# A change to a kernel

A Trainium2 kernel in raw Bass. Each change is traced through the code before it is run; then its result is given, and at the end why.

## The inputs

From the reference program:

~~~python
D_MODEL = 1024
BATCH = 1
SEQ = 128
DEPTH = 2
DEC_BATCH = 1
DEC_SEQ = 128
PAST_LEN = 128
GRID_W = 64
HEAD_DIM = 64
ROPE_THETA = 10000.0
ROPE_FREQS = HEAD_DIM // 4
Q_BLOCK = 128
RMS_EPS = 1e-6
N_EVEN = (DEPTH + 1) // 2
N_ODD = DEPTH // 2
A_Q_HEADS = 8
A_KV_HEADS = 2
A_GROUP = A_Q_HEADS // A_KV_HEADS
B_HEADS = 4
B_V_DIM = 2 * HEAD_DIM
A_Q_W = A_Q_HEADS * HEAD_DIM
A_KV_W = A_KV_HEADS * HEAD_DIM
B_QK_W = B_HEADS * 2 * HEAD_DIM
B_V_W = B_HEADS * B_V_DIM
AB_IN = A_Q_W + 2 * A_KV_W + 2 * B_QK_W + B_V_W
AB_OUT = A_Q_W + B_V_W
AB_SPLITS = (A_Q_W, A_Q_W + A_KV_W, A_Q_W + 2 * A_KV_W, A_Q_W + 2 * A_KV_W + B_QK_W,
             A_Q_W + 2 * A_KV_W + 2 * B_QK_W)
C_HEADS = 16
C_WIDTH = C_HEADS * HEAD_DIM
NA_ROWS = 8
NA_COLS = 16
N_EXPERTS = 16
N_GROUPS = 4
EXPERTS_PER_GROUP = N_EXPERTS // N_GROUPS
TOP_K = 2
D_EXPERT = 1024
kernel_name = 'hybrid_diffusion_prefix_step'
F32 = jnp.float32
~~~

The reference program's inputs, by name, type and shape:

~~~text
x_prompt: float32 [1, 128, 1024]
x_sample: float32 [1, 128, 1024]
cache_a_k: float32 [1, 1, 128, 2, 64]
cache_a_v: float32 [1, 1, 128, 2, 64]
cache_b_k: float32 [1, 1, 128, 4, 2, 64]
cache_b_v: float32 [1, 1, 128, 4, 128]
cache_c_k: float32 [1, 1, 128, 16, 64]
cache_c_v: float32 [1, 1, 128, 16, 64]
c: float32 [1, 1024]
c_ctx: float32 [1024]
w_mod: float32 [2, 1024, 6144]
b_mod: float32 [2, 6144]
norm_mix: float32 [2, 1024]
norm_ffn: float32 [2, 1024]
w_in_ab: float32 [1, 1024, 2304]
w_out_ab: float32 [1, 1024, 1024]
a_q_norm: float32 [1, 64]
a_k_norm: float32 [1, 64]
b_q_norm: float32 [1, 64]
b_k_norm: float32 [1, 64]
lam_q1: float32 [1, 64]
lam_k1: float32 [1, 64]
lam_q2: float32 [1, 64]
lam_k2: float32 [1, 64]
b_subln: float32 [1, 128]
w_in_c: float32 [1, 1024, 3072]
w_out_c: float32 [1, 1024, 1024]
c_q_norm: float32 [1, 64]
c_k_norm: float32 [1, 64]
c_rpb: float32 [1, 16, 15, 31]
w_router: float32 [1024, 16]
b_router: float32 [16]
w_gate: float32 [2, 16, 1024, 1024]
w_up: float32 [2, 16, 1024, 1024]
w_down: float32 [2, 16, 1024, 1024]
~~~

## The kernel

This version passes the check below. Parts that the changes do not touch are left out, as marked.

~~~python
import numpy as np
import concourse.bass as bass
from concourse import mybir
from contextlib import ExitStack
F32 = mybir.dt.float32
I32 = mybir.dt.int32
ALU = mybir.AluOpType
ACT = mybir.ActivationFunctionType
AX = mybir.AxisListType
D = 1024
P = 128
DC = D // P
TT = 2
LAYERS = 2
HD = 64
# ... lines 16 to 21 left out
NE, NG, EG = 16, 4, 4
# ... lines 23 to 25 left out
UC = 512
SLOTS = 6
CAP = 64
ROUNDS_MAX = TT * P // CAP
PAIRS = NE // 2
MOE_UNITS = 12
# ... lines 32 to 37 stand in the diff
                  ("upper", P), ("ones", P), ("iota", CAP), ("selg", 8),
                  ("neg", P), ("low4", 16), ("cos", HD), ("ssin", HD), ("thr", ROUNDS_MAX - 1),
                  ("before", ROUNDS_MAX * NE)):
    CONST[_name] = (_at, _n)
    _at += _n
# ... lines 43 to 47 left out
        at, n = CONST[name]
# ... lines 49 to 64 left out
    for half, pos in enumerate((np.arange(P) // GRID_W, np.arange(P) % GRID_W)):
# ... lines 66 to 144 left out
def released(l):
    order = [("mod", 0, 0, k) for k in range(4)] if l == 0 else [("mod", 1, 1, 0)]
# ... lines 147 to 197 left out
def build(nc, a):
    ctx = ExitStack()
    with ctx:
        def sb(name, shape, dt=F32):
            return ctx.enter_context(nc.sbuf_tensor(name, shape, dt))
        def sem(name):
            return ctx.enter_context(nc.semaphore(name))
        ring = [sb(f"ring{i}", [P, DC, UC]) for i in range(SLOTS)]
        flat = [r[:, :, :].rearrange("p c n -> p (c n)") for r in ring]
# ... lines 207 to 210 left out
        work = sb("work", [P, 15360])
        const = sb("const", [P, NCONST])
        gates = sb("gates", [P, LAYERS, UC])
        gbuf = sb("gbuf", [P, 4, UC])
        tmp = sb("tmp", [P, 2, UC])
# ... lines 216 to 251 left out
        bank = [ctx.enter_context(nc.psum_tensor(f"bank{i}", [P, 512], F32)) for i in range(8)]
# ... lines 253 to 268 left out
        def xn(kind, t):
            if kind:
                return tmp[:, :, :].rearrange("p u n -> p (u n)")
            return work[:, 11264 + D * t:11264 + D * (t + 1)]
        def oT(l, t, c, n=1):
            at = 3072 * t + P * c + (2304 - 4 * P if l == 0 and c >= 4 else 0)
            return work[:, at:at + n * P]
        ahead = [work[:, at:at + 4 * D].rearrange("p (c n) -> p c n", c=4) for at in (7168, 3072)]
        def kept_rows(e, c, j):
            if e == 0:
                at = (1024, 2048, 14080, 0)[c] + UC * j
                return spare[:, UC * j:UC * (j + 1)] if c == 3 else work[:, at:at + UC]
            return (gbuf[:, 2 + j, :], gbuf[:, j, :], tmp[:, j, :], (early, m4)[j][:, :])[c]
        y = work[:, 1024:3072].rearrange("p (t d) -> p t d", t=2)
        hT_flat = hT[:, :, :].rearrange("p c n -> p (c n)")
        hgT = hT_flat[:, 0:1024].rearrange("p (c s) -> p c s", c=8)
        hidT = hT_flat[:, 1024:2048].rearrange("p (c s) -> p c s", c=8)
# ... lines 286 to 291 stand in the diff
        gpick = work[:, 13568:13824].rearrange("p (t s) -> p t s", t=2)
        GT = work[:, 13824:14080].rearrange("p (t q) -> p t q", t=2)
        filled = sem("bank_filled")
        emptied = {"act": sem("bank_emptied_act"), "dve": sem("bank_emptied_dve")}
        last_mod = [sem(f"last_first_mod_loaded{r}") for r in range(2)]
# ... lines 297 to 303 stand in the diff
        ld_x = [sem(f"ld_x{t}") for t in range(TT)]
        ld_cache = [sem(f"ld_cache{l}") for l in range(LAYERS)]
        ld_bias = sem("ld_bias")
        turns = sem("turns")
        out_kv = [sem(f"out_kv{l}") for l in range(LAYERS)]
        out_y = sem("out_y")
        cleared = sem("cleared")
        sig_ready, cond_ready, lam_dot, lam_exp, lam_ready = (
            sem(n) for n in ("sig_ready", "cond_ready", "lam_dot", "lam_exp", "lam_ready"))
        gate_spread = [sem(f"gate_spread{t}") for t in range(TT)]
        gates_out = sem("gates_out")
        gate_rows = nc.dram_tensor("gate_rows", (LAYERS, TT, D), F32, kind="Internal").ap()
        copies, bias_copied = nc.dram_tensor("bias_copies", (16, 3, 64, 32), F32, kind="Internal").ap(), sem("bias_copied")
        mod_used, mod_emptied, mod_ready, gates_taken = (
            sem(n) for n in ("mod_used", "mod_emptied", "mod_ready", "gates_taken"))
        half_squares = sem("half_squares")
        power_asked, power_taken = sem("power_asked"), sem("power_taken")
        ssq_ready, xn_ready, x_ready = sem("ssq_ready"), sem("xn_ready"), sem("x_ready")
        copied, squares, normed, bias_masked = sem("qkv_copied"), sem("squares"), sem("qk_normed"), sem("bias_masked")
        max_ready, shared, o_ready = (sem(n) for n in ("max_ready", "probs_shared", "o_ready"))
        prompt_scored = sem("prompt_scored")
        router_scaled = sem("router_scaled")
        logit_max, mask_ready, rounds_ready = (sem(n) for n in ("logit_max", "mask_ready", "rounds_ready"))
# ... lines 327 to 333 stand in the diff
        powers = {}
        for l in range(LAYERS):
            n = SQUARED[l] // HD
            powers["norm", l, 0, 1], powers["norm", l, 0, 0] = ss[:, 1:2], ss[:, 0:1]
            powers["qk", l, 1], powers["qk", l, 0] = hss[:, 32:32 + n], hss[:, 0:n]
            if l == 0:
                powers["sub", 0, 1], powers["sub", 0, 0] = hss[:, 32:36], hss[:, 32:36]
            powers["norm", l, 1, 1], powers["norm", l, 1, 0] = ss[:, 1:2], ss[:, 0:1]
        jobs = [j for j in psum_jobs() if j]
        number = {name: k for k, (name, _) in enumerate(jobs)}
# ... lines 344 to 348 left out
        one, other = ("modT", 0, 0), ("hT", 0, 0, 1, 1)
# ... lines 350 to 371 left out
        def moe_slot(l, k):
            return MOE_RING[l][k % SLOTS]
# ... lines 374 to 379 left out
        def used(n, k):
            if isinstance(n, int):
                return SLOTS + OUTSIDE + ring_turn(n, k) + 1
            return n * MOE_UNITS + (SLOTS + k + 1)
        def fill(name):
            return number[name] + 1
# ... lines 386 to 389 left out
        def read_at(unit):
            if unit[0] == "mod":
                l, group, k = unit[1:]
                return mod_used, mods_used[unit]
            kind, l, u = unit
            return filled, fill({"in": ("qkv", l, u, 0), "out": ("wo", l, u, 0)}[kind])
        def emptied_by(name):
            return emptied[engine_of[name]], done_at[name]
        def bank_of(name):
            return bank[1 + number[name] % 7]
        w_in = [a["w_in_ab"][0], a["w_in_c"][0]]
        w_out = [a["w_out_ab"][0], a["w_out_c"][0]]
        def unit_cols(u):
            kind, l, i = u
            return min(UC, QKV_COLS[l] - i * UC) if kind == "in" else UC
        def unit_src(u):
            kind, l, i = u
            w = {"in": w_in[l], "out": w_out[l]}[kind]
            order = "(c p) n -> p c n" if kind == "out" else "(p c) n -> p c n"
            return w[:, i * UC:i * UC + unit_cols(u)].rearrange(order, p=P)
# ... lines 410 to 415 left out
        def _(sp):
            def load(g):
                u, slot = units[g], dense_slot(g)
                if u[0] == "mod":
                    l, group, k = u[1:]
                    src = a["w_mod"][l].rearrange("(p r) n -> p r n", r=8)[:, 2 * k:2 * k + 2, GC * group:GC * (group + 1)]
                    sp.dma_start(rows2[slot][:, :, :], src).then_inc(dense_ld[slot], 16)
                else:
                    sp.dma_start(ring[slot][:, :, 0:unit_cols(u)], unit_src(u)).then_inc(dense_ld[slot], 16)
            def experts(l):
                def load(k, at, to, loaded):
                    w, half = [(a["w_gate"], 0), (a["w_gate"], 1), (a["w_up"], 0), (a["w_up"], 1),
                               (a["w_down"], 0), (a["w_down"], 1)][k // 2]
                    flat_w = w[l].rearrange("e k n -> (e k n)")[bass.ds(at, D * D)]
                    order = "(h p r) -> h p r" if k >= 8 else "(p h r) -> h p r"
                    sp.dma_start(to, flat_w.rearrange(order, h=2, p=P)[half]).then_inc(loaded, 16)
                def load_in_turn(k, at, wait):
                    slot = moe_slot(l, k - OUTSIDE)
                    sp.wait_ge(moe_used[l], wait)
                    sp.sem_inc(turns, 1)
                    load(k, at, flat[slot], moe_ld[l][slot])
                def load_early(n, k):
                    o = ring_turn(n, k)
                    slot = moe_slot(l, o)
                    sp.wait_ge(moe_used[l], OUTSIDE + o + 1)
                    load(k, (2 * n + k % 2) * D * D, flat[slot], moe_ld[l][slot])
                def units_of(n, i):
                    at = [sp.snap(i * (2 * D * D) + e * D * D) for e in range(2)]
                    for k in range(MOE_UNITS):
# ... lines 445 to 461 stand in the diff
                    load(k, (k % 2) * D * D, flat[slot], moe_ld[l][slot])
                def load_ahead(e):
                    load(SLOTS + e, e * D * D, ahead[e].rearrange("p c n -> p (c n)"), ahead_ld[l][e])
                def load_kept(e, c, j=None):
                    src = a["w_down"][l].rearrange("e k n -> (e k n)")[e * D * D:(e + 1) * D * D].rearrange("(h p r) -> h p r", h=2, p=P)[0]
                    for half in (0, 1) if j is None else (j,):
                        at = D * c + UC * half
                        sp.dma_start(kept_rows(e, c, half), src[:, at:at + UC]).then_inc(M[l][f"kept_loaded{e}"], 16)
# ... lines 470 to 497 left out
                sp.wait_ge(filled, fill(("modT", 1, 2 * l)))
# ... lines 499 to 510 left out
                more = sp.value_load(rounds[0:1, 0:1], min_val=0, max_val=ROUNDS_MAX - 1)
# ... lines 512 to 519 left out
            for g in range(N0):
                if g >= SLOTS:
                    sp.wait_ge(*room_for(g))
                if g == 3:
                    sp.dma_start(x[:, 1, :], a["x_sample"][0]).then_inc(ld_x[1], 16)
                    for r in range(2):
                        src = a["w_mod"][0].rearrange("(p r) n -> p r n", r=8)[:, 6 + r, 0:GC]
# ... lines 527 to 533 left out
            more = experts(0)
# ... lines 535 to 541 left out
            for t, name in ((1, "y_sample"), (0, "y_prompt")):
                for u in range(2):
                    cols = slice(u * UC, (u + 1) * UC)
# ... lines 545 to 548 left out
        def _(pool):
# ... lines 550 to 563 left out
            for name in ("cache_a_k", "cache_a_v", "cache_b_k", "cache_b_v"):
                src = a[name][0, 0]
                src = src.rearrange("k h s d -> k (h s d)") if len(src.shape) == 4 else src.rearrange("k h d -> k (h d)")
# ... lines 567 to 580 left out
            for d in range(3):
                src = bass.AP(rpb.tensor, rpb.offset + (d + 6) * 31, [[15 * 31, 16], [0, 64], [1, 32]])
# ... lines 583 to 594 left out
            for l in range(LAYERS):
                if l == 1:
# ... lines 597 to 602 left out
                    for r in range(2):
                        for r2 in range(2):
                            src = bass.AP(copies.tensor, copies.offset + (r2 - r + 1) * 64 * 32 + 15, [[31, 64], [3 * 64 * 32, 16], [1, 64]])
# ... lines 606 to 626 left out
        def _(pe):
            order = iter(range(len(jobs)))
# ... lines 629 to 634 left out
            def arrived(u):
                g = unit_no[u]
                slot = dense_slot(g)
# ... lines 638 to 644 left out
            def mod(l, group, k):
                halves = (l, group, k) == (0, 0, 3)
                w = rows2[3 if halves else arrived(("mod", l, group, k))]
                if k == 0 and 3 * l + group:
                    pe.wait_ge(mod_emptied, 3 * l + group)
                for r in range(2):
                    if halves:
                        if r == 1:
                            norm(0, 0, 1)
                            keep_busy(3, bank[7])
                        pe.wait_ge(last_mod[r], 16)
                    for j in range(4):
                        rows, cols = slice(32 * j, 32 * j + 32), w[:, r, :]
                        if 2 * group + j // 2 in (2, 5):
                            out, cols = sums_bank[rows, :], cols[:, UC * j:UC * (j + 1)]
                        else:
                            out = sums_bank[rows, :].rearrange("m (p c) -> m p c", c=4)
                            cols = cols[:, D * (j // 2):D * (j // 2 + 1)].rearrange("p (q c) -> p q c", c=8)[:, :, 4 * (j % 2):4 * (j % 2) + 4]
                        ins = pe.matmul(out, cond[:, 2 * k + r, :], cols, start=(k, r) == (0, 0), stop=(k, r) == (3, 1),
                                        tile_position=(0, 32 * j))
                ins.then_inc(mod_used, 1)
# ... lines 666 to 673 left out
            def norm(l, kind, t):
                pe.wait_ge(xn_ready, 4 * l + 2 * kind + 2 - t)
                for h in range(2):
                    transposes(("hT", l, kind, t, h), [channels(xn(kind, t), 4 * h + i) for i in range(4)])
# ... lines 678 to 718 left out
            def scores(l, j):
# ... lines 720 to 724 left out
                banks = [bank_free(("S", l, t, b, e)) for e in range(2)]
# ... lines 726 to 742 left out
            def values(l, j):
# ... lines 744 to 758 left out
                elif l == 0:
                    for kc in range(1 + t):
                        for e in range(2):
                            ins = pe.matmul(ob[64 * e:64 * e + 64, 0:2 * P], keys(kc, 640 + HD * b, 128 + HD * b, HD),
                                            pt[:, 4 * kc + 2 * e:4 * kc + 2 * e + 2, :], start=kc == 0, stop=kc == t,
                                            tile_position=(0, 64 * e))
                else:
                    for i in range(2):
                        for kc in range(1 + t):
                            for e in range(2):
                                at = HD * (4 * b + 2 * i + e)
                                ins = pe.matmul(ob[64 * e:64 * e + 64, i * P:(i + 1) * P], keys(kc, 2 * C_W + at, C_W + at, HD),
                                                pt[:, 4 * kc + 2 * e + i, :], start=kc == 0, stop=kc == t,
                                                tile_position=(0, 64 * e))
# ... lines 773 to 838 left out
            def experts(l):
# ... lines 840 to 851 left out
                def scatter(n):
                    for h in range(2):
                        pe.wait_ge(m[f"yd{h}_ready"], n)
# ... lines 855 to 857 left out
                def product(n, k, banks, lhs, ready, half_done=None):
                    early = isinstance(n, int)
                    turn_of = ring_turn(n, k) if early else k - OUTSIDE
                    kept = turn_of is None
                    apart = kept and (n, k) == (0, SLOTS + 2)
                    slots = [0, 0] if kept else [moe_slot(l, turn_of + e) for e in range(2)]
                    h = k // 2 % 2
                    for e in range(2):
                        if apart:
                            pe.wait_ge(m[f"kept_loaded{e}"], 128)
                        elif kept:
                            pe.wait_ge(ahead_ld[l][e], 16 * (n + 1))
                        else:
                            pe.wait_ge(moe_ld[l][slots[e]], (0 if early else 32 * n) + 16 * (1 + turn_of // SLOTS))
                    def weights(e, c, j):
                        if apart:
                            return kept_rows(e, c, j)
                        return (ahead[e] if kept else rows4[slots[e]])[:, c, j * UC:(j + 1) * UC]
                    pe.wait_ge(ready, 2 * n + 1 + h)
                    for j in range(2):
                        if (k, j) == (0, 1):
                            pe.wait_ge(ready, 2 * n + 2)
                        for c in range(4):
                            for e in range(2):
                                ins = pe.matmul(bank[banks[j]][64 * e:64 * e + 64, :], lhs[:, 4 * h + c, 64 * e:64 * e + 64],
                                                weights(e, c, j),
                                                start=(h, c) == (0, 0), stop=(h, c) == (1, 3), tile_position=(0, 64 * e))
                                if (j, c) == (1, 3) and not kept:
                                    ins.then_inc(moe_used[l], 1)
                        if early and (n, k, j) == (0, SLOTS, 1):
# ... lines 888 to 909 stand in the diff
                        i = 4 + 2 * u + t
                        pe.matmul(bank[4 + 2 * t + u][:, :], K("selg")[:, i:i + 1].to_broadcast([P, P]), gates[:, l, :],
                                  start=True, stop=True).then_inc(m["gates_spread"], 1)
# ... lines 913 to 921 stand in the diff
                    for c in range(4):
                        ins = pe.transpose(bank[4 + h][:, c * P:(c + 1) * P], quarter(hid, h, c), K("ident"))
                    ins.then_inc(m["ht_done"], 1)
                last = number["modT", 1, 0] if l == 0 else number["pos", 1]
                before, behind = ([jobs[k][0] for k in range(last - 6, last + 1) if (bank_of(jobs[k][0]) is bank[1]) == first] for first in (True, False))
# ... lines 927 to 930 left out
                pe.sem_inc(moe_used[l], SLOTS + OUTSIDE)
                def pair(n, final=False):
                    product(n, 0, (0, 1), hgT, m["hg_ready"])
                    if not (isinstance(n, int) and n == 0):
                        scatter(n)
                    pe.wait_ge(m["gates_picked"], n + 1)
                    for t in range(TT):
# ... lines 938 to 962 stand in the diff
                    keep_busy(5)
                gather(0, first=True)
                for name in behind:
                    pe.wait_ge(*emptied_by(name))
                pair(0)
                pair(1)
                pe.wait_ge(rounds_ready, l + 1)
                more = pe.value_load(rounds[0:1, 0:1], min_val=0, max_val=ROUNDS_MAX - 1)
                with pe.Fori(2, more * PAIRS + (PAIRS - 1)) as n:
                    pair(n)
                pair(more * PAIRS + (PAIRS - 1), final=True)
                last_scatter(more * PAIRS + PAIRS)
                return more
            pe.wait_ge(ld_first, 16)
            pe.wait_ge(ld_vec, 80)
            for name, rows in ((("vecT",), vecs), (("bT",), bvec)):
                n, b = rows.shape[0], bank_free(name)
                for c in range(DC):
                    ins = pe.transpose(b[:, c * n:(c + 1) * n], channels(rows, c), K("ident")[0:n, 0:n])
                ins.then_inc(filled, 1)
            pe.wait_ge(cond_ready, 1)
            for k in range(4):
                mod(0, 0, k)
            for l in range(LAYERS):
                if l == 1:
                    mod(1, 1, 0)
                    pe.wait_ge(M[0]["y_added"], more * (4 * PAIRS) + (4 * PAIRS + 4))
                else:
                    mod_transposed(0, 0)
                if l == 1:
                    norm(1, 0, 1)
                meanwhile(l, "front")
                attention(l)
                more = experts(l)
        @block.scalar
        def _(act):
            for row, src in ((0, a["c_ctx"]), (1, a["c"]), (2, a["norm_mix"]), (4, a["norm_ffn"])):
                n = 2 if row >= 2 else 1
                src = src.rearrange("(r p) -> r p", p=D) if len(src.shape) == 1 else src
                act.dma_start(vecs[row:row + n, :], src).then_inc(ld_vec, 16)
            act.dma_start(bvec, a["b_mod"].rearrange("l (r p) -> (l r) p", p=D)).then_inc(ld_vec, 16)
            act.dma_start(const[:, 0:NFIRST], a["tables"][:, 0:NFIRST]).then_inc(ld_first, 16)
            def mod(l, group):
                g = 3 * l + group
                act.wait_ge(mod_used, 4 * g + 4)
                if g:
                    act.wait_ge(filled, fill(("modT",) + divmod(g - 1, 3)))
                    act.wait_ge(gates_taken, 2 * l + max(group - 1, 0))
                act.activation(m4[:, :], sums_bank[:, :], ACT.Copy).then_inc(mod_emptied, 1)
            def norm(l, kind, t):
                done = 4 * (2 * l + kind)
                if halved(l, kind, t):
                    for u in range(2):
                        act.wait_ge(x_ready, done - 1 - 2 * t + u)
                        at = t + 4 * u
                        act.activation(xn(kind, t)[:, u * UC:(u + 1) * UC], x[:, t, u * UC:(u + 1) * UC], ACT.Square,
                                       accum_out=ss[:, at:at + 1]).then_inc(half_squares if u == 0 else ssq_ready, 1)
                    return
                act.wait_ge(*((ld_x[t], 16) if done == 0 else (x_ready, done - 2 * t)))
                act.activation(xn(kind, t), x[:, t, :], ACT.Square, accum_out=ss[:, t:t + 1]).then_inc(ssq_ready, 1)
            def modulate(l, kind, t):
                act.wait_ge(mod_ready, 2 * l + kind + 1)
                name = ("hT", l, kind, t, 0)
                act.wait_ge(filled, fill(name))
                for c in range(8 if (kind, t) == (1, 0) else 4):
                    if c == 4:
                        ins.then_inc(emptied["act"], 1)
                        name = ("hT", l, 1, 0, 1)
                        act.wait_ge(filled, fill(name))
                    ins = act.activation(hT[:, c, t * P:(t + 1) * P], bank_of(name)[:, c % 4 * P:(c % 4 + 1) * P], ACT.Identity,
                                         bias=modc[:, l, 2 * kind, t, c:c + 1], scale=modc[:, l, 2 * kind + 1, t, c:c + 1])
                ins.then_inc(emptied["act"], 1)
            def rows_transposed(l):
                name = ("xT", l, 0)
                act.wait_ge(filled, fill(name))
                act.activation(hT[:, 0:4, 0:P], bank_of(name)[:, :].rearrange("p (c q) -> p c q", c=4), ACT.Copy).then_inc(emptied["act"], 1)
# ... lines 1039 to 1060 left out
            def heads_transposed(l, t):
                own = P * t
                for i in range(2 + K_JOBS[l, t]):
                    name = ("T", l, t, i)
                    act.wait_ge(filled, fill(name))
                    src = bank_of(name)[:, :].rearrange("p (c q) -> p c q", c=4)
# ... lines 1067 to 1132 left out
            def experts(l):
                m = M[l]
                def gathered(n):
                    for h in range(2):
                        act.wait_ge(m["gathered"], 2 * n + h + 1)
                        act.activation(hgT[:, 4 * h:4 * h + 4, :], bank[h][:, :].rearrange("p (c s) -> p c s", c=4),
                                       ACT.Copy).then_inc(m["hg_ready"], 1)
                def hidden_transposed(n, h):
                    act.wait_ge(m["ht_done"], 2 * n + h + 1)
                    act.activation(hidT[:, 4 * h:4 * h + 4, :], bank[4 + h][:, :].rearrange("p (c s) -> p c s", c=4),
                                   ACT.Copy).then_inc(m["ht_ready"], 1)
                def sigmoid(n, h):
                    if h == 0:
                        act.wait_ge(m["gate_half"], n + 1)
                    else:
                        act.wait_ge(moe_used[l], used(n, 3))
                    act.activation(sg[:, h * UC:(h + 1) * UC], bank[h][:, :], ACT.Sigmoid).then_inc(m["sig_done"], 1)
                def pair(n, final=False):
                    act.wait_ge(m["gt_done"], n + 1)
                    act.activation(GT[:, :, :], bank[3][:, 0:2 * P].rearrange("p (t q) -> p t q", t=2),
                                   ACT.Copy).then_inc(m["gt_ready"], 1)
                    sigmoid(n, 0)
                    sigmoid(n, 1)
                    if final:
                        for i, (t, u) in enumerate(((1, 0), (1, 1), (0, 0), (0, 1))):
                            act.wait_ge(m["gates_spread"], i + 1)
                            act.activation(gbuf[:, 2 * t + u, :], bank[4 + 2 * t + u][:, :], ACT.Copy).then_inc(m["gates_ready"], 1)
                    hidden_transposed(n, 0)
# ... lines 1161 to 1168 stand in the diff
                act.wait_ge(rounds_ready, l + 1)
                more = act.value_load(rounds[0:1, 0:1], min_val=0, max_val=ROUNDS_MAX - 1)
                with act.Fori(2, more * PAIRS + (PAIRS - 1)) as n:
                    pair(n)
                pair(more * PAIRS + (PAIRS - 1), final=True)
            act.wait_ge(*emptied_by(("vecT",)))
            act.activation(sig[:, :], vT[:, 0:16], ACT.Sigmoid).then_inc(sig_ready, 1)
            for l in range(LAYERS):
                norm(l, 0, 1)
                if l == 0:
                    mod(0, 0)
                else:
                    norm(l, 0, 0)
                modulate(l, 0, 1)
# ... lines 1183 to 1201 left out
        def _(dve):
# ... lines 1203 to 1207 left out
            def ask(which, n):
                v = powers[which]
                dve.tensor_scalar(v, v, 1.0 / n, EPS, ALU.mult, ALU.add).then_inc(power_asked, 1)
            def taken(which):
                dve.wait_ge(power_taken, list(powers).index(which) + 1)
            def mod(l, group):
                name = ("modT", l, group)
                dve.wait_ge(filled, fill(name))
                columns = bank_of(name)[:, :].rearrange("p (c j s) -> p s j c", c=4, j=4)[:, 0:TT, :, :]
                shaped = [v for v in (2 * group, 2 * group + 1) if v not in (2, 5)]
                for v in shaped:
                    v4, j = v - v // 3, 2 * (v % 2)
                    ins = dve.tensor_tensor(modc[:, l, v4, :, :].rearrange("p t (j c) -> p t j c", j=2), columns[:, :, j:j + 2, :],
                                            bT[:, 48 * l + 8 * v:48 * l + 8 * v + 8].rearrange("p (j c) -> p j c", j=2).unsqueeze(1).to_broadcast([P, TT, 2, 4]),
                                            ALU.add)
                ins.then_inc(emptied["dve"], 1)
                for v in (2, 5):
                    if v // 2 == group:
                        dve.wait_ge(ld_gb, 128)
                        for u in range(2):
                            j = 2 * (v % 2) + u
                            rows = slice(32 * j, 32 * j + 2)
                            if v == 2:
                                ins = dve.tensor_tensor(gates[rows, l, :], gates[rows, l, :], m4[rows, :], ALU.add)
                            else:
                                ins = dve.tensor_copy(gates[rows, l, :], m4[rows, :])
                        ins.then_inc(gates_taken, 1)
                if group != 1:
                    dve.wait_ge(*emptied_by(name))
                    dst, g0 = modc[:, l, 1 if group == 0 else 3, :, :], 16 + 8 * group + 8 * l
                    dve.scalar_tensor_tensor(out=dst, in0=dst, scalar=1.0, in1=vT[:, g0:g0 + 8].unsqueeze(1).to_broadcast([P, TT, DC]),
                                             op0=ALU.add, op1=ALU.mult).then_inc(mod_ready, 1)
                if group == 2:
                    dve.wait_ge(mod_ready, 2 * l + 2)
                    dve.wait_ge(ld_router, 32)
                    dve.tensor_tensor(wr0, wr[:, :, :], modc[:, l, 3, 0, :].unsqueeze(2).to_broadcast([P, DC, NE]), ALU.mult).then_inc(router_scaled, 1)
# ... lines 1244 to 1256 left out
            def modulate(l, kind, t):
                dve.wait_ge(mod_ready, 2 * l + kind + 1)
                name = ("hT", l, kind, t, 1)
                dve.wait_ge(filled, fill(name))
                for c in range(4):
                    ins = dve.tensor_scalar(hT[:, 4 + c, t * P:(t + 1) * P], bank_of(name)[:, c * P:(c + 1) * P],
                                            modc[:, l, 2 * kind + 1, t, 4 + c:5 + c], modc[:, l, 2 * kind, t, 4 + c:5 + c],
                                            ALU.mult, ALU.add)
                ins.then_inc(emptied["dve"], 1)
# ... lines 1266 to 1311 left out
            def rotate():
# ... lines 1313 to 1324 left out
                for lo, n in ROPED:
                    cols = slice(lo, lo + n * HD)
# ... lines 1327 to 1390 left out
            def out_project(l, u, t):
                name, k, cols = ("wo", l, u, t), 2 * t + u, slice(u * UC, (u + 1) * UC)
# ... lines 1393 to 1429 left out
            def beaten(out, values, groups, width):
# ... lines 1431 to 1434 left out
                more = cmp[:, 0:n].rearrange("p (g i j) -> p g i j", i=width, j=width)
# ... lines 1436 to 1442 left out
            def router(l):
                flat = lambda v: v[:, :, :].rearrange("p t e -> p (t e)")
# ... lines 1445 to 1482 left out
                    ins = dve.tensor_tensor(table(slot_t, t), by_rounds(slot_of[:, t, :]), K("before").rearrange("p (r e) -> p r e", e=NE), ALU.add)
# ... lines 1484 to 1489 left out
            def experts(l):
# ... lines 1491 to 1497 left out
                def gated_one_hots(n):
# ... lines 1499 to 1503 left out
                    ins.then_inc(m["gates_picked"], 1)
# ... lines 1505 to 1509 left out
                def gated(n, h):
                    dve.wait_ge(m["sig_done"], 2 * n + h + 1)
                    half = slice(h * UC, (h + 1) * UC)
                    dve.tensor_tensor(hid[:, half], sg[:, half], bank[h][:, :], ALU.mult).then_inc(m["gate_taken"], 1)
                def hidden(n, h):
                    dve.wait_ge(m["gate_taken"], 2 * n + h + 1)
                    half = slice(h * UC, (h + 1) * UC)
                    if h == 0:
                        dve.wait_ge(m["up_half"], n + 1)
                    elif isinstance(n, int) and n == 0:
                        dve.wait_ge(m["up_done"], 1)
                    else:
                        dve.wait_ge(moe_used[l], used(n, 7))
                    dve.tensor_tensor(hid[:, half], hid[:, half], bank[2 + h][:, :], ALU.mult).then_inc(m["hid_done"], 1)
                def add_scattered(n):
                    for h in range(2):
                        for t in (1, 0):
                            dve.wait_ge(m["scattered"], 4 * n + (2 * h + 2 - t))
                            cols = slice(h * UC, (h + 1) * UC)
                            dve.tensor_tensor(y[:, t, cols], y[:, t, cols], bank[4 + 2 * t + h][:, :], ALU.add).then_inc(m["y_added"], 1)
                def add_earlier(n):
                    dve.wait_ge(m["y_added"], 4 * n + 4)
                    dve.wait_ge(m["gates_ready"], 4)
                    for u in range(2):
                        for t in range(TT):
                            cols = slice(u * UC, (u + 1) * UC)
# ... lines 1536 to 1547 stand in the diff
                    dve.wait_ge(m["gt_done"], n + 1)
                    if not final:
                        one_hots(n + 1)
                    gated(n, 0)
                    gated(n, 1)
                    hidden(n, 0)
                    hidden(n, 1)
# ... lines 1555 to 1560 stand in the diff
                dve.sem_inc(m["y_added"], 4)
                first_one_hots()
                slots(l)
                gated_one_hots(0)
                count_rounds(l)
                if l == 0:
                    mod(1, 0)
                pair(0)
                pair(1)
                more = dve.value_load(rounds[0:1, 0:1], min_val=0, max_val=ROUNDS_MAX - 1)
                with dve.Fori(2, more * PAIRS + (PAIRS - 1)) as n:
                    pair(n)
                pair(more * PAIRS + (PAIRS - 1), final=True)
                end = more * PAIRS + PAIRS
                add_last(end, 0, 1)
                add_last(end, 1, 1)
                if l == 0:
                    norm_asked(1, 0, 1)
                    normed_rows(1, 0, 1)
                add_last(end, 0, 0)
                add_last(end, 1, 0)
                if l == 0:
                    norm_asked(1, 0, 0)
                    normed_rows(1, 0, 0)
            for name, dst in ((("vecT",), vT), (("bT",), bT)):
                dve.wait_ge(filled, fill(name))
                dve.tensor_copy(dst[:, :].rearrange("p (r c) -> p c r", c=DC),
                                bank_of(name)[:, 0:dst.shape[1]].rearrange("p (c r) -> p c r", c=DC)).then_inc(emptied["dve"], 1)
            dve.wait_ge(sig_ready, 1)
            dve.wait_ge(cleared, 2)
            dve.tensor_tensor(cond[:, :, 0:2].rearrange("p c t -> p t c"), vT[:, 0:16].rearrange("p (t c) -> p t c", t=2),
                              sig[:, :].rearrange("p (t c) -> p t c", t=2), ALU.mult).then_inc(cond_ready, 1)
            for l in range(LAYERS):
                if l == 0:
                    norm_asked(0, 0, 1)
                    normed_rows(0, 0, 1)
                    mod(0, 0)
                modulate(l, 0, 1)
                if l == 0:
                    norm_asked(0, 0, 0)
                    normed_rows(0, 0, 0)
                meanwhile(l, "front")
                qk_asked(l, 1)
                if l == 0:
                    dve.wait_ge(ld_small, 16 * 11)
                    then(dve.tensor_tensor(lamw[:, :, :], lamv[:, 0:4:2, :], lamv[:, 1:4:2, :], ALU.mult))
                    dve.tensor_reduce(lam[:, 0:2], lamw[:, :, :], AX.X, ALU.add).then_inc(lam_dot, 1)
                    then(dve.tensor_scalar(subg[:, :], subg[:, :], 1.0 - LAM_INIT, None, ALU.mult))
# ... lines 1609 to 1615 left out
                modulate(l, 1, 1)
# ... lines 1617 to 1633 left out
def kernel(**inputs):
# ... lines 1635 to 1644 left out
    for name, shape in _OUTS:
        flat = nc.dram_tensor("out_" + name, (P, int(np.prod(shape)) // P), F32, kind="ExternalOutput").ap()
# ... lines 1647 to 1650 left out
~~~

## The check

Each version is built for the chip and then run in the instruction-level simulator with its race detector on. The run must end, and the outputs must be finite and agree with the reference within bounds. A version can fail by a data race, a semaphore race, a deadlock, NaN or inf, wrong values, a read of memory that it has not written, or a refusal by the build. The simulator fills memory that was never written with NaN and refuses most reads of bytes that still belong to an earlier tile. The race detector takes semaphore waits and drains, with what follows from them, as order. Queue order serves between TensorE's matmuls and transposes, except in the row-tile case below; on another engine it does not order a compute instruction's write after an earlier compute instruction's read, whatever the distance. It also counts as data races, when nothing orders them, two engines on one PSUM bank and 32-partition quadrant, reads included; two matmuls from different row tiles of one tiling mode into one bank and quadrant; and two Pool instructions in which different Q7 cores both read or both write the same 16 partitions, the cores being counted from each operand's start partition. A wait on an engine's compute instruction covers its earlier compute instructions. Most reads of SBUF or PSUM bytes last written under another tensor's name are refused, padding included.

## Change 1, to the kernel above

~~~diff
--- before.py
+++ after.py
@@ -32,6 +32,7 @@
 GC = 4 * UC
 AHEAD = 4
 OUTSIDE = AHEAD + 2
+LAST_PIECES = [(6, 0, 2), (6, 2, 4), (8, 0, 2), (8, 2, 4), (10, 0, 2), (10, 2, 3), (10, 3, 4)]
 CONST = {}
 _at = 0
 for _name, _n in (("ident", P), ("mhalf", HD),
@@ -286,6 +287,7 @@
         sg = work[:, 0:1024]
         hid = sg
         yd = work[:, 14080:15104]
+        ydg = [work[:, 3072:4096], work[:, 4096:5120]]
         def htok(t):
             return work[:, 12288 - D * t:13312 - D * t]
         pick = work[:, 13312:13568].rearrange("p (t s) -> p t s", t=2)
@@ -297,7 +299,7 @@
         dense_ld = [sem(f"dense_loaded{i}") for i in range(SLOTS)]
         moe_used = [sem(f"moe_used{l}") for l in range(LAYERS)]
         moe_ld = [[sem(f"moe_loaded{l}_{i}") for i in range(SLOTS)] for l in range(LAYERS)]
-        last_ld = [[sem(f"last_loaded{l}_{h}") for h in range(2)] for l in range(LAYERS)]
+        last_ld = [[sem(f"last_loaded{l}_{i}") for i in range(len(LAST_PIECES))] for l in range(LAYERS)]
         ahead_ld = [[sem(f"ahead_loaded{l}_{e}") for e in range(2)] for l in range(LAYERS)]
         ld_first, ld_const, ld_vec, ld_gb, ld_small, ld_router = (
             sem(n) for n in ("ld_first_const", "ld_const", "ld_vec", "ld_gate_bias", "ld_small", "ld_router"))
@@ -327,7 +329,7 @@
         dve_step = sem("dve_step")
         M = [{n: sem(f"{n}{l}") for n in (
             "up_done", "picked", "gathered", "hg_ready", "sig_done", "hid_done", "scattered", "y_added",
-            "gates_spread", "gates_ready", "kept_loaded0", "kept_loaded1", "gates_picked", "gt_done", "gt_ready", "ht_done", "ht_ready", "yd0_ready", "yd1_ready", "gate_half", "up_half", "down_half", "gate_taken")} for l in range(LAYERS)]
+            "gates_spread", "gates_ready", "kept_loaded0", "kept_loaded1", "gates_picked", "gt_done", "gt_ready", "ht_done", "ht_ready", "yd0_ready", "yd1_ready", "gate_half", "up_half", "down_half", "gate_taken", "yd_gated")} for l in range(LAYERS)]
         def halved(l, kind, t):
             return (l, kind, t) in HALVED
         HALVED = [(0, 1, 0), (1, 0, 1), (1, 1, 0)]
@@ -445,17 +447,17 @@
                         load_in_turn(k, at[k % 2], n * MOE_UNITS + (k + 1))
                 def last_units(n):
                     at = [(2 * (PAIRS - 1) + e) * D * D for e in range(2)]
-                    for k in range(MOE_UNITS - 2):
+                    for k in range(LAST_PIECES[0][0]):
                         load_in_turn(k, at[k % 2], n * MOE_UNITS + (k + 1))
-                    for half in range(2):
+                    for i, (k, c0, c1) in enumerate(LAST_PIECES):
+                        w, order = (a["w_up"], "(p h r) -> h p r") if k < 8 else (a["w_down"], "(h p r) -> h p r")
                         for e in range(2):
-                            k = MOE_UNITS - 2 + e
-                            slot = moe_slot(l, k - OUTSIDE)
-                            src = a["w_down"][l].rearrange("e k n -> (e k n)")[at[e]:at[e] + D * D].rearrange("(h p r) -> h p r", h=2, p=P)[1]
-                            if half == 0:
-                                sp.wait_ge(moe_used[l], n * MOE_UNITS + (k + 1))
-                            cols = slice(2 * D * half, 2 * D * (half + 1))
-                            sp.dma_start(flat[slot][:, cols], src[:, cols]).then_inc(last_ld[l][half], 16)
+                            slot = moe_slot(l, k + e - OUTSIDE)
+                            src = w[l].rearrange("e k n -> (e k n)")[at[e]:at[e] + D * D].rearrange(order, h=2, p=P)[k // 2 % 2]
+                            if c0 == 0:
+                                sp.wait_ge(moe_used[l], n * MOE_UNITS + (k + e + 1))
+                            cols = slice(D * c0, D * c1)
+                            sp.dma_start(flat[slot][:, cols], src[:, cols]).then_inc(last_ld[l][i], 16)
                 def load_first(k):
                     slot = moe_slot(l, k)
                     sp.wait_ge(*read_at(free_order[l][k - SLOTS]))
@@ -888,22 +890,23 @@
                             ins.then_inc(m["up_done"], 1)
                         if half_done and j == 0:
                             ins.then_inc(half_done, 1)
-                def last_product(n):
-                    k = MOE_UNITS - 2
+                def last_product(n, k, banks, lhs, half_done):
+                    h = k // 2 % 2
                     slots = [moe_slot(l, k + e - OUTSIDE) for e in range(2)]
-                    pe.wait_ge(m["ht_ready"], 2 * n + 2)
-                    for half in range(2):
-                        pe.wait_ge(last_ld[l][half], 32)
+                    for i, (unit, c0, c1) in enumerate(LAST_PIECES):
+                        if unit != k:
+                            continue
+                        pe.wait_ge(last_ld[l][i], 32)
                         for j in range(2):
-                            for c in range(2 * half, 2 * half + 2):
+                            for c in range(c0, c1):
                                 for e in range(2):
-                                    ins = pe.matmul(bank[6 + j][64 * e:64 * e + 64, :], hidT[:, 4 + c, 64 * e:64 * e + 64],
+                                    ins = pe.matmul(bank[banks[j]][64 * e:64 * e + 64, :], lhs[:, 4 * h + c, 64 * e:64 * e + 64],
                                                     rows4[slots[e]][:, c, j * UC:(j + 1) * UC],
-                                                    start=False, stop=c == 3, tile_position=(0, 64 * e))
+                                                    start=(h, c) == (0, 0), stop=(h, c) == (1, 3), tile_position=(0, 64 * e))
                                     if (j, c) == (1, 3):
                                         ins.then_inc(moe_used[l], 1)
-                            if (half, j) == (1, 0):
-                                ins.then_inc(m["down_half"], 1)
+                            if half_done and (c1, j) == (4, 0):
+                                ins.then_inc(half_done, 1)
                 def expert_gate_rows(t):
                     pe.wait_ge(gates_taken, 2 * l + 2)
                     for u in range(2):
@@ -913,9 +916,8 @@
                 def last_scatter(n):
                     for t in (1, 0):
                         for h in range(2):
-                            if t == 1:
-                                pe.wait_ge(m[f"yd{h}_ready"], n)
-                            pe.matmul(bank[4 + 2 * t + h][:, :], GT[:, t, :], yd[:, h * UC:(h + 1) * UC],
+                            pe.wait_ge(m["yd_gated"], 3 - 2 * t + h)
+                            pe.matmul(bank[2 * (1 - t) + h][:, :], GT[:, t, :], ydg[t][:, h * UC:(h + 1) * UC],
                                       start=True, stop=True).then_inc(m["scattered"], 1)
                 def hidden_transposed(n, h):
                     pe.wait_ge(m["hid_done"], 2 * n + h + 1)
@@ -938,25 +940,30 @@
                         ins = pe.transpose(bank[3][:, t * P:(t + 1) * P], gpick[:, t, :], K("ident"))
                     ins.then_inc(m["gt_done"], 1)
                     product(n, 2, (0, 1), hgT, m["hg_ready"], m["gate_half"])
-                    pe.wait_ge(m["gt_ready"], n + 1)
                     if final:
                         pe.wait_ge(m["y_added"], 4 * n + 4)
                         expert_gate_rows(1)
+                        expert_gate_rows(0)
+                    pe.wait_ge(m["gt_ready"], n + 1)
                     product(n, 4, (2, 3), hgT, m["hg_ready"])
                     if final:
-                        expert_gate_rows(0)
+                        last_product(n, 6, (2, 3), hgT, m["up_half"])
                         pe.wait_ge(m["gates_ready"], 4)
-                    product(n, 6, (2, 3), hgT, m["hg_ready"], m["up_half"])
+                    else:
+                        product(n, 6, (2, 3), hgT, m["hg_ready"], m["up_half"])
                     if not (isinstance(n, int) and n == 0):
                         pe.wait_ge(m["y_added"], 4 * n + 4)
                     hidden_transposed(n, 0)
                     if not final:
                         gather(n + 1)
                     hidden_transposed(n, 1)
-                    product(n, 8, (6, 7), hidT, m["ht_ready"])
                     if final:
-                        last_product(n)
+                        pe.wait_ge(m["ht_ready"], 2 * n + 1)
+                        last_product(n, 8, (6, 7), hidT, None)
+                        pe.wait_ge(m["ht_ready"], 2 * n + 2)
+                        last_product(n, 10, (6, 7), hidT, m["down_half"])
                     else:
+                        product(n, 8, (6, 7), hidT, m["ht_ready"])
                         product(n, 10, (6, 7), hidT, m["ht_ready"], m["down_half"])
                 pe.sem_inc(m["scattered"], 4)
                 if AHEAD > 2:
@@ -1161,8 +1168,9 @@
                     if not final:
                         gathered(n + 1)
                     hidden_transposed(n, 1)
-                    act.wait_ge(moe_used[l], used(n, 11))
-                    act.activation(yd[:, UC:2 * UC], bank[7][:, :], ACT.Copy).then_inc(m["yd1_ready"], 1)
+                    if not final:
+                        act.wait_ge(moe_used[l], used(n, 11))
+                        act.activation(yd[:, UC:2 * UC], bank[7][:, :], ACT.Copy).then_inc(m["yd1_ready"], 1)
                 gathered(0)
                 pair(0)
                 pair(1)
@@ -1536,12 +1544,12 @@
                             then(dve.tensor_tensor(tmp[:, t, :], y[:, t, cols], gbuf[:, 2 * t + u, :], ALU.mult))
                             ins = dve.tensor_tensor(x[:, t, cols], x[:, t, cols], tmp[:, t, :], ALU.add)
                     then(ins)
+                def gate_down(t, u):
+                    dve.tensor_tensor(ydg[t][:, u * UC:(u + 1) * UC], bank[6 + u][:, :], gbuf[:, 2 * t + u, :], ALU.mult).then_inc(m["yd_gated"], 1)
                 def add_last(n, u, t):
                     count, cols = 2 * (1 - t) + u + 1, slice(u * UC, (u + 1) * UC)
                     dve.wait_ge(m["scattered"], 4 * n + count)
-                    dve.tensor_tensor(tmp[:, u, :], bank[4 + 2 * t + u][:, :], gbuf[:, 2 * t + u, :], ALU.mult).then_inc(m["y_added"], 1)
-                    dve.wait_ge(m["y_added"], 4 * n + count)
-                    dve.tensor_tensor(x[:, t, cols], x[:, t, cols], tmp[:, u, :], ALU.add).then_inc(x_ready, 1)
+                    dve.tensor_tensor(x[:, t, cols], x[:, t, cols], bank[2 * (1 - t) + u][:, :], ALU.add).then_inc(x_ready, 1)
                 def pair(n, final=False):
                     if not (isinstance(n, int) and n == 0):
                         add_scattered(n)
@@ -1555,6 +1563,13 @@
                     if final:
                         add_earlier(n)
                     dve.wait_ge(m["down_half"], n + 1)
+                    if final:
+                        gate_down(1, 0)
+                        dve.wait_ge(moe_used[l], used(n, 11))
+                        gate_down(1, 1)
+                        gate_down(0, 0)
+                        gate_down(0, 1)
+                        return
                     dve.tensor_copy(yd[:, 0:UC], bank[6][:, :]).then_inc(m["yd0_ready"], 1)
                     if isinstance(n, int) and n == 0:
                         then(dve.memset(work[:, 1024:3072], 0.0))
~~~

### Trace

1. The hunks in order.
- `LAST_PIECES`: seven pieces of units 6, 8 and 10.
- `ydg`: two views, work[3072:4096] and work[4096:5120].
- `last_ld`: seven semaphores per layer instead of two. `yd_gated` joins M.
- SP `last_units`: units 0 to 5 go in turn; 6 to 11 go by pieces into ring slots.
- PE `last_product`: takes k, banks, lhs and half_done.
- PE `last_scatter`: waits on `yd_gated`, reads `ydg[t]`, writes banks 0 to 3.
- PE `pair`: both gate rows now stand before product 4; units 6 to 11 of the final pair use `last_product`.
- ACT: the bank 7 copy to yd is skipped when final.
- DVE: `gate_down` added; `add_last` loses its product and its `y_added` increment; the final `pair` returns early.

2. Pieces on SP. For (6,0,2) e is 0 and 1, the slots are `moe_slot(l, 0)` and `moe_slot(l, 1)`, and `order` is "(p h r) -> h p r" with half 6//2%2 = 1. Columns 0:2048 of the 4096 in a row are copied. (6,2,4) gives 2048:4096, (10,2,3) gives 2048:3072 and (10,3,4) gives 3072:4096. Each piece posts 2 × 16 = 32 on its own `last_ld[l][i]`, which `pe.wait_ge(last_ld[l][i], 32)` matches. The room wait stands at c0 == 0, n·12 + k + e + 1, the form that `load_in_turn` uses. Units 6 to 9 no longer increment `turns`; no printed line waits on it.

3. `last_product` flags. For k = 6, h = 1: no start, stop at c = 3, continuing product 4's group in banks 2 and 3. For k = 8, h = 0: start at c = 0, for each j and e. The two e write partitions 0–63 and 64–127, different quadrants, so the clears stay apart. For k = 10, h = 1 and stop is at c = 3. `moe_used` rises twice per k, at (j, c) == (1, 3), as `product` does, so used(n, 7) and used(n, 11) still hold. `half_done` fires at c1 == 4, j = 0, once bank[banks[0]] is complete.

4. Readiness in the final pair. Unit 6 reads hgT chunks 4–7; product 0 already waited `hg_ready` 2n+2. Unit 8 reads hidT chunks 0–3 after `ht_ready` 2n+1, and unit 10 chunks 4–7 after 2n+2. This closes.

5. Gate rows. Both calls write banks 4–7 after `y_added` reaches 4n+4, so `add_scattered(n)` has read them. ACT copies them in the order (1,0), (1,1), (0,0), (0,1), which is PE's issue order. Does PE overwrite banks 4–7 too soon? `pe.wait_ge(m["gates_ready"], 4)` stands before `hidden_transposed` and unit 8. Closed. ACT reaches these copies after both sigmoids, which need only products 0 and 2, so there is no cycle there.

6. `gate_down`. (1,0) reads bank 6 after `down_half` n+1; PE then writes only bank 7. (1,1) reads bank 7 after used(n, 11). gbuf was written under `gates_ready` 4, which `add_earlier` awaits. A product with one PSUM input and an SBUF output is legal for VectorE, as the Trainium skill's PSUM page allows one PSUM tensor input. The ydg bytes lie under ahead[1], at 3072:7168. Its printed readers are the kept products of integer n, and the final pair is at least n = 7, far behind waits on PE. Closed.

7. `last_scatter`. Its waits are 3−2t+h: 1, 2 for t = 1 and 3, 4 for t = 0, in the order of the four `gate_down` calls. Banks 0 and 1 were read by `sigmoid` and `gated`, and 2 and 3 by `hidden`; all precede `gate_down` on DVE, or are awaited by it. `add_last(end, u, t)` reads bank 2(1−t)+u at `scattered` 4·end + count, the matching order. Closed inside the layer.

8. The removed increment. Who waits for the four `y_added` counts of the old `add_last`? Let N = more·8 + 7, the final pair.
- `dve.sem_inc(m["y_added"], 4)` gives 4.
- `add_scattered(n)` runs for n = 1 to N and gives 4 each: 4 + 4N. With more = 0, N = 7 and the sum is 32.
- The old `add_last` gave four more: 36.
The final pair's waits ask 4N+4 = 32, which is met. PE at l == 1, however, keeps `pe.wait_ge(M[0]["y_added"], more * (4 * PAIRS) + (4 * PAIRS + 4))`, which is 36 for more = 0. For general more it is 32·more + 36, while the supply is 4 + 4(8·more + 7) = 32·more + 32. The wait is four short for every value of more.

9. Could another increment supply the four? The old `add_last` waited exactly 4n + count on this semaphore, with n = end: 33, 34, 35, 36 for more = 0, each straight after its own increment. That fits a supply of 32 before it, with nothing left over. The diff adds no `y_added` increment, and its only new DVE counter is `yd_gated`. The new `add_last` increments `x_ready` only. The PE wait lies in no hunk. PE therefore stops there for ever, before layer 1's `norm`, and everything that needs layer 1's transposes stops behind it.

10. Does another fault come sooner? PE issues `mod(1, 1, 0)` ahead of that wait, writing `sums_bank`. Its definition is left out. Jobs rotate through banks 1 to 7 and the eight bank tensors fill PSUM, which suggests bank 0. If so, `add_last(end, 0, 1)` reads bank 0 on DVE, and nothing printed orders that read before PE's new matmuls: `mod_emptied` 4 comes from an older copy, and the last `yd_gated` precedes `add_last`. The skill's PSUM page makes such a pair on one bank and quadrant a collision. `arrived` and the SP lines that load the unit are left out, so this order cannot be settled in full.

11. Other places. x is written by `add_earlier` and then by `add_last`; `then(ins)` stands between. yd is no longer read in the final pair, so dropping ACT's copy leaves no waiter on `yd0_ready` or `yd1_ready` at end: `scatter` runs for n up to N and waits n, which pairs 0 to N−1 supply.

12. Weighing. Certain from printed lines on every schedule: PE's wait for 32·more + 36 on a semaphore that ends at 32·more + 32. A bank 0 race just before it is plausible, but rests on a definition left out. The forecast is a hang at the start of layer 1, with a data race as the rival.

Verdict before the run: it deadlocks (chance of passing: 3 in 100).

### Result

The version failed with a data race.

~~~text
PsumBankConflict: PSUM bank conflict (core 0): PE WRITE(bank0) and the earlier DVE READ(bank0) both use PSUM bank 0, partitions 0-31, and nothing orders them: the earlier instruction is DVE instruction #352 and engine PE is only synchronized with DVE instructions through #351.
Prior Instruction I-5108 : DVE TensorTensor wait:S[scattered0]>=R[DVE_tmp_5105] out=[dt.float32@x_set+1024:[[2048, 128], [1, 512]]] in=[dt.float32@x_set+1024:[[2048, 128], [1, 512]], dt.float32@bank0_set:[[512, 128], [1, 512]]] op=AluOpType.add  update:S[x_ready]++1
Current Instruction I-2482 :  PE Matmult wait:S[mod_emptied]>=4 out=[dt.float32@bank0_set:[[512, 32], [1, 512]]] in=[dt.float32@ring1_set:[[4096, 128], [1, 512]], dt.float32@cond_set:[[256, 128], [1, 32]]] start_tensor_calc=True stop_tensor_calc=False tile_size=(128, 32) tile_position=(0, 0) 
~~~

## Trying a fix

Step 10: Matmult I-2482 of `mod(1, 1, 0)`, with the wait `mod_emptied` 4, is not ordered after I-5108, DVE #352, `add_last(end, 0, 1)` reading bank 0. PE must await `x_ready` 5. Behind it, steps 8 and 9's wait is four short; `x_ready` 8 replaces it, covering banks 1 to 3.

~~~diff
--- before.py
+++ after.py
@@ -993,6 +993,7 @@
             for l in range(LAYERS):
                 if l == 1:
+                    pe.wait_ge(x_ready, 5)
                     mod(1, 1, 0)
-                    pe.wait_ge(M[0]["y_added"], more * (4 * PAIRS) + (4 * PAIRS + 4))
+                    pe.wait_ge(x_ready, 8)
                 else:
                     mod_transposed(0, 0)
~~~

`norm` on ACT fixes the counts: 4 before `add_last`, then 5 to 8. PE thus enters bank 0 after its read and banks 1 to 3 after theirs, and the short wait is gone. No printed DVE line between needs layer 1's PE work. Risks are a left-out wait on `y_added` 36, or a left-out load into the `ydg` bytes while `last_scatter` reads them. A pass is likely. Chance of passing: 80 in 100.

The patched version passed the check.

The pass confirms that a wait for the reader of bank 0 cures the race. The patched version was not run on a chip. The hang behind it was removed by count, never seen in a run, and neither wait was tested alone. PE's early `mod(1, 1, 0)` now starts only after the first final addition; `norm(1, 0, 1)` follows all four.

## Why change 1 failed

A PSUM bank and quadrant that one engine reads and another writes needs an order between them; the check and the Trainium skill's PSUM page agree. Before the change `add_last` read banks 4 to 7, so `mod(1, 1, 0)` shared no bank with it, and the `y_added` wait came before later jobs. A run on a chip could go wrong too: the page reports `PSUM_COLLISION` and wrong read data on overlap, and a matmul that came before the read would replace the sum.

The trace in hindsight. Step 12 went wrong. It ranked the `y_added` wait first, although step 10 had noted that `mod(1, 1, 0)` stands before that wait on PE. The race needs no step past the wait, so it is met first.

Step 10 holds: the bank 0 that it suggested is the bank that the messages name for both instructions.

Step 11 says too broadly that yd is no longer read in the final pair: `scatter(n)` still runs there and waits for the yd halves of the pair before it. Gone are the final pair's own copies to yd and `last_scatter`'s waits for them, so its conclusion about the waiters stands.

Step 8's count holds: 32·more + 32 supplied, 32·more + 36 awaited. That hang lies behind the race and was not run.

To carry over. When a change moves a result to another PSUM bank, find the accesses of that bank and its quadrants that come before and after, across the layer boundary too, and check that each is ordered with the result's write and with its read wherever the engines differ, where two matmuls come from different row tiles of one tiling mode, and where one engine other than TensorE makes both accesses to overlapping bytes and one of them is a write. Rank a race before a hang on one queue when that queue issues the race's instruction first and the race needs no step past the wait that hangs.
